# Staging buffers of the weight stream: fixed raw tiles with a fourth place in X's space, scratch rooms moved into X's space, and new unit orders

A Trainium2 kernel in Tile, reviewed for correctness before it was run.

## The reference

~~~python
import math
import jax, jax.numpy as jnp
from jax import lax
import numpy as np
D_MODEL = 2048
BATCH = 1
SEQ = 256
DEPTH = 1
HGRN_WIDTH = D_MODEL // 2
HGRN_HEAD_DIM = 128
HGRN_HEADS = HGRN_WIDTH // HGRN_HEAD_DIM
CHUNK = 64
ATTN_WIDTH = D_MODEL - HGRN_WIDTH
ATTN_HEAD_DIM = 128
ATTN_HEADS = ATTN_WIDTH // ATTN_HEAD_DIM
ATTN_KV_HEADS = 2
KV_WIDTH = ATTN_KV_HEADS * ATTN_HEAD_DIM
WINDOW = 128
ATTN_BLOCK = 128
KEY_SPAN = ATTN_BLOCK + 2 * WINDOW
REL_BUCKETS = 32
REL_MAX_DIST = 128
D_FF = 5632
EPS = 1e-6
NEG_INF = -1e30
IN_SPLITS = (HGRN_WIDTH, HGRN_WIDTH, HGRN_WIDTH, HGRN_WIDTH, HGRN_WIDTH, ATTN_WIDTH, KV_WIDTH, KV_WIDTH)
IN_COLS = sum(IN_SPLITS)
kernel_name = "hymba_hgrn2_swa_macaron_sandwich"
def rms_norm(x, gain):
    xf = x.astype(jnp.float32)
    y = xf * lax.rsqrt(jnp.mean(xf * xf, axis=-1, keepdims=True) + EPS)
    return (y * gain.astype(jnp.float32)).astype(x.dtype)
def swiglu(x, w_gate_up, w_down):
    gate, up = jnp.split(x @ w_gate_up, 2, axis=-1)
    return (jax.nn.silu(gate) * up) @ w_down
def hgrn_chunk_scan(q, k, v, log_f):
    b_, h_, l_, dk = q.shape
    dv = v.shape[-1]
    n = l_ // CHUNK
    q = q.reshape(b_, h_, n, CHUNK, dk)
    k = k.reshape(b_, h_, n, CHUNK, dk)
    log_f = log_f.reshape(b_, h_, n, CHUNK, dk)
    v = v.reshape(b_, h_, n, CHUNK, dv)
    cum = jnp.cumsum(log_f, axis=3)
    last = cum[:, :, :, -1:, :]
    q_dec = q * jnp.exp(cum)
    k_dec = k * jnp.exp(-cum)
    k_tail = k * jnp.exp(last - cum)
    lower = jnp.tril(jnp.ones((CHUNK, CHUNK), dtype=bool))
    scores = jnp.einsum('bhnck,bhnsk->bhncs', q_dec, k_dec)
    scores = jnp.where(lower, scores, 0.0)
    o_intra = jnp.einsum('bhncs,bhnsv->bhncv', scores, v)
    kv_chunk = jnp.einsum('bhnsk,bhnsv->bhnkv', k_tail, v)
    chunk_decay = jnp.exp(last[:, :, :, 0, :])
    def step(state, inp):
        kv_n, dec_n = inp
        return dec_n[..., None] * state + kv_n, state
    init = jnp.zeros((b_, h_, dk, dv), kv_chunk.dtype)
    _, prev = lax.scan(step, init, (jnp.moveaxis(kv_chunk, 2, 0), jnp.moveaxis(chunk_decay, 2, 0)))
    prev = jnp.moveaxis(prev, 0, 2)
    o_inter = jnp.einsum('bhnck,bhnkv->bhncv', q_dec, prev)
    return (o_intra + o_inter).reshape(b_, h_, l_, dv)
def hgrn2_mixer(q, i, f_fwd_logit, f_bwd_logit, g, lb_fwd, lb_bwd, out_gain):
    b_, l_, _ = q.shape
    def heads(t):
        return t.astype(jnp.float32).reshape(b_, l_, HGRN_HEADS, HGRN_HEAD_DIM).transpose(0, 2, 1, 3)
    qh, vh = heads(q), heads(i)
    def direction(f_logit, lb, flip):
        lb = lb.astype(jnp.float32).reshape(HGRN_HEADS, 1, HGRN_HEAD_DIM)
        f = lb + (1.0 - lb) * jax.nn.sigmoid(heads(f_logit))
        log_f, k = jnp.log(f), 1.0 - f
        qq, vv = qh, vh
        if flip:
            qq, vv, k, log_f = (jnp.flip(t, axis=2) for t in (qq, vv, k, log_f))
        o = hgrn_chunk_scan(qq, k, vv, log_f)
        return jnp.flip(o, axis=2) if flip else o
    o = direction(f_fwd_logit, lb_fwd, False) + direction(f_bwd_logit, lb_bwd, True)
    o = o.transpose(0, 2, 1, 3)
    o = o * lax.rsqrt(jnp.mean(o * o, axis=-1, keepdims=True) + EPS)
    o = o * out_gain.astype(jnp.float32).reshape(HGRN_HEADS, HGRN_HEAD_DIM)
    o = o.reshape(b_, l_, HGRN_WIDTH) * jax.nn.silu(g.astype(jnp.float32))
    return o.astype(q.dtype)
def t5_buckets(rel):
    nb = REL_BUCKETS // 2
    max_exact = nb // 2
    bucket = (rel > 0).astype(np.int32) * nb
    n = np.abs(rel)
    large = max_exact + (np.log(np.maximum(n, 1) / max_exact) / np.log(REL_MAX_DIST / max_exact)
                         * (nb - max_exact)).astype(np.int32)
    large = np.minimum(large, nb - 1)
    return bucket + np.where(n < max_exact, n, large).astype(np.int32)
def window_attention(q, k, v, sink, rel_table):
    b_, l_, _ = q.shape
    nb = l_ // ATTN_BLOCK
    grp = ATTN_HEADS // ATTN_KV_HEADS
    qb = q.reshape(b_, nb, ATTN_BLOCK, ATTN_KV_HEADS, grp, ATTN_HEAD_DIM)
    def band(t):
        tp = jnp.pad(t, ((0, 0), (WINDOW, WINDOW), (0, 0)))
        tp = tp.reshape(b_, nb + 2, ATTN_BLOCK, ATTN_KV_HEADS, ATTN_HEAD_DIM)
        return jnp.concatenate([tp[:, :-2], tp[:, 1:-1], tp[:, 2:]], axis=2)
    kb, vb = band(k), band(v)
    scores = jnp.einsum('bncxgd,bnsxd->bxgncs', qb, kb).astype(jnp.float32) / math.sqrt(ATTN_HEAD_DIM)
    c = np.arange(ATTN_BLOCK)[:, None]
    s = np.arange(KEY_SPAN)[None, :]
    rel = s - WINDOW - c
    bias = rel_table.astype(jnp.float32)[t5_buckets(rel)]
    bias = jnp.transpose(bias, (2, 0, 1)).reshape(ATTN_KV_HEADS, grp, 1, ATTN_BLOCK, KEY_SPAN)
    key_pos = np.arange(nb)[:, None, None] * ATTN_BLOCK - WINDOW + s[None]
    valid = (np.abs(rel)[None] <= WINDOW) & (key_pos >= 0) & (key_pos < l_)
    scores = jnp.where(valid, scores + bias, NEG_INF)
    sink_col = jnp.broadcast_to(sink.astype(jnp.float32).reshape(1, ATTN_KV_HEADS, grp, 1, 1, 1),
                                scores.shape[:-1] + (1,))
    probs = jax.nn.softmax(jnp.concatenate([scores, sink_col], axis=-1), axis=-1)[..., :KEY_SPAN]
    out = jnp.einsum('bxgncs,bnsxd->bncxgd', probs.astype(v.dtype), vb)
    return out.reshape(b_, l_, ATTN_WIDTH)
def setup_inputs(seed: int = 0) -> dict:
    key = jax.random.key(seed)
    ks = jax.random.split(key, 20)
    f32 = jnp.float32
    def w(k, shape, fan_in):
        return jax.random.normal(k, shape, f32) * fan_in ** -0.5
    def gain(k, shape):
        return 1.0 + 0.02 * jax.random.normal(k, shape, f32)
    return {
        "x": jax.random.normal(ks[0], (BATCH, SEQ, D_MODEL), f32),
        "pre_norm_ffn1": gain(ks[1], (DEPTH, D_MODEL)),
        "post_norm_ffn1": gain(ks[2], (DEPTH, D_MODEL)),
        "w_ffn1_gate_up": w(ks[3], (DEPTH, D_MODEL, 2 * D_FF), D_MODEL),
        "w_ffn1_down": w(ks[4], (DEPTH, D_FF, D_MODEL), D_FF),
        "pre_norm_mix": gain(ks[5], (DEPTH, D_MODEL)),
        "post_norm_mix": gain(ks[6], (DEPTH, D_MODEL)),
        "w_mix_in": w(ks[7], (DEPTH, D_MODEL, IN_COLS), D_MODEL),
        "hgrn_lower_bounds_fwd": 0.1 * jax.random.normal(ks[8], (DEPTH + 1, HGRN_WIDTH), f32),
        "hgrn_lower_bounds_bwd": 0.1 * jax.random.normal(ks[9], (DEPTH + 1, HGRN_WIDTH), f32),
        "hgrn_out_norm": gain(ks[10], (DEPTH, HGRN_WIDTH)),
        "attn_sink": 0.5 * jax.random.normal(ks[11], (DEPTH, ATTN_HEADS), f32),
        "w_mix_out": w(ks[12], (DEPTH, HGRN_WIDTH + ATTN_WIDTH, D_MODEL), HGRN_WIDTH + ATTN_WIDTH),
        "pre_norm_ffn2": gain(ks[13], (DEPTH, D_MODEL)),
        "post_norm_ffn2": gain(ks[14], (DEPTH, D_MODEL)),
        "w_ffn2_gate_up": w(ks[15], (DEPTH, D_MODEL, 2 * D_FF), D_MODEL),
        "w_ffn2_down": w(ks[16], (DEPTH, D_FF, D_MODEL), D_FF),
        "rel_bias_table": 0.5 * jax.random.normal(ks[17], (REL_BUCKETS, ATTN_HEADS), f32),
    }
def reference(x, pre_norm_ffn1, post_norm_ffn1, w_ffn1_gate_up, w_ffn1_down, pre_norm_mix,
              post_norm_mix, w_mix_in, hgrn_lower_bounds_fwd, hgrn_lower_bounds_bwd, hgrn_out_norm,
              attn_sink, w_mix_out, pre_norm_ffn2, post_norm_ffn2, w_ffn2_gate_up, w_ffn2_down,
              rel_bias_table):
    lb_fwd_all = jnp.cumsum(jax.nn.softmax(hgrn_lower_bounds_fwd.astype(jnp.float32), axis=0), axis=0)
    lb_bwd_all = jnp.cumsum(jax.nn.softmax(hgrn_lower_bounds_bwd.astype(jnp.float32), axis=0), axis=0)
    split_at = np.cumsum(IN_SPLITS)[:-1].tolist()
    for layer in range(DEPTH):
        ff = swiglu(rms_norm(x, pre_norm_ffn1[layer]), w_ffn1_gate_up[layer], w_ffn1_down[layer])
        x = x + 0.5 * rms_norm(ff, post_norm_ffn1[layer])
        h = rms_norm(x, pre_norm_mix[layer])
        q_h, i_h, f_fwd, f_bwd, g_h, q_a, k_a, v_a = jnp.split(h @ w_mix_in[layer], split_at, axis=-1)
        y_h = hgrn2_mixer(q_h, i_h, f_fwd, f_bwd, g_h, lb_fwd_all[layer], lb_bwd_all[layer],
                          hgrn_out_norm[layer])
        y_a = window_attention(q_a, k_a, v_a, attn_sink[layer], rel_bias_table)
        mixed = jnp.concatenate([y_h.astype(x.dtype), y_a.astype(x.dtype)], axis=-1) @ w_mix_out[layer]
        x = x + rms_norm(mixed, post_norm_mix[layer])
        ff = swiglu(rms_norm(x, pre_norm_ffn2[layer]), w_ffn2_gate_up[layer], w_ffn2_down[layer])
        x = x + 0.5 * rms_norm(ff, post_norm_ffn2[layer])
    return x
_drawn_inputs = setup_inputs
def setup_inputs(seed=0):
    import zlib
    import numpy as np
    out = dict(_drawn_inputs(seed))
    spreads = {}
    factors = {'post_norm_ffn1': 3.557,
     'post_norm_mix': 3.98,
     'hgrn_out_norm': 11.974,
     'attn_sink': 86.2,
     'pre_norm_ffn2': 17.918,
     'post_norm_ffn2': 96.523,
     'rel_bias_table': 2.712}
    for name, (base, spread) in spreads.items():
        noise = np.random.default_rng([zlib.crc32(name.encode()), seed]).standard_normal(out[name].shape)
        drawn = base * np.exp(spread * noise) if base else spread * noise
        out[name] = __import__('jax').numpy.asarray(drawn.astype(out[name].dtype))
    for name, factor in factors.items():
        out[name] = (out[name] * factor).astype(out[name].dtype)
    return out
~~~

## The kernel before

This version passed the check below.

Parts that the change does not touch are left out, as marked.

~~~python
import math
from contextlib import ExitStack
import numpy as np
import concourse.bass as bass
import concourse.tile as tile
from concourse import mybir
from concourse.masks import make_identity
from concourse._compat import with_exitstack
F32 = mybir.dt.float32
F32R = mybir.dt.float32r
U8 = mybir.dt.uint8
I32 = mybir.dt.int32
BF16 = mybir.dt.bfloat16
AF = mybir.ActivationFunctionType
ALU = mybir.AluOpType
AX = mybir.AxisListType
P = 128
D = 2048
T = 256
DFF = 5632
KT = D // P
EPS = 1e-6
NEG = -1e30
CHUNK = 64
HEADS = 8
HD = 128
WINDOW = 128
REL_BUCKETS = 32
REL_MAX_DIST = 128
REL_W = 512
@with_exitstack
def hymba_layer_kernel(
    ctx: ExitStack,
    tc: tile.TileContext,
    x: bass.AP,
# ... lines 36 to 54 left out
    trimask: bass.AP,
    out: bass.AP,
):
    nc = tc.nc
    const = ctx.enter_context(tc.tile_pool(name="const", bufs=1))
    xp = ctx.enter_context(tc.tile_pool(name="xp", bufs=1))
    rawp = ctx.enter_context(tc.tile_pool(name="rawp", bufs=3))
    hip = ctx.enter_context(tc.tile_pool(name="hip", bufs=5))
    lop = ctx.enter_context(tc.tile_pool(name="lop", bufs=5))
    psum = ctx.enter_context(tc.tile_pool(name="psum", bufs=4, space=bass.MemoryType.PSUM))
    dram = ctx.enter_context(tc.tile_pool(name="dram", bufs=1, space=bass.MemoryType.DRAM))
    uid = [0]
    def nm(s):
        uid[0] += 1
        return f"{s}_{uid[0]}"
    def pa():
        return psum.tile([P, 512], F32, tag="pa", name=nm("pa"))
    def pb():
        return psum.tile([P, 512], F32, tag="pb", name=nm("pb"))
    def new_X():
        return xp.tile([P, 2, D], F32, tag="X", name=nm("X"))
# ... lines 76 to 79 left out
    warm = const.tile([P, 4], F32, tag="warm", name="warm")
    nc.vector.memset(warm, 0.0)
    nc.scalar.activation(warm, warm, AF.Silu)
    ident = const.tile([P, P], F32, tag="ident", name="ident")
    make_identity(nc, ident)
    ones = const.tile([P, P], F32, tag="ones", name="ones")
    nc.vector.memset(ones, 1.0)
    mhalf = const.tile([P, 4], F32, tag="mhalf", name="mhalf")
    nc.vector.memset(mhalf, -0.5)
    stat = ctx.enter_context(tc.tile_pool(name="stat", bufs=4))
    stat.tile([P, 104], F32, tag="line", name="line", bufs=1)
    def to_columns(srcs, tag, eng):
        rows = const.tile([P, P], F32, tag="rows", name=nm("rows"))
        r0 = 0
        for src in srcs:
            n = src.shape[0] // P
            eng.dma_start(rows[r0 : r0 + n, :], src.rearrange("(j p) -> j p", p=P))
            r0 += n
        cols = const.tile([P, r0], F32, tag=tag, name=tag)
        ps = pb()
        nc.tensor.transpose(ps[:, :r0], rows[:r0, :], ident[:r0, :r0])
        nc.vector.tensor_copy(cols, ps[:, :r0])
        return cols
    idle = stat.tile([P, 512], BF16, tag="jk", name="idle", bufs=1)
    nc.vector.memset(idle, 0.0)
    def busy(n):
        bank = pb()
        for i in range(n):
            nc.tensor.matmul(bank, idle[:, 0:P], idle, start=(i == 0), stop=(i == n - 1))
    busy(5)
    gain1 = to_columns([pre_norm_ffn1[0]], "gain1", nc.sync)
    load_x(0, 0)
    busy(2)
    R = const.tile([P, T], F32, tag="R", name="R")
    scales = const.tile([P, 8], F32, tag="scales", name="scales")
    rs2, two, rest = (scales[:, 2 * i : 2 * i + 2] for i in range(3))
    def load(src, between=None):
        raw = rawp.tile([P, 2048], F32, tag="raw", name=nm("raw"))
        if len(src.shape) == 4:
            dst = raw.rearrange("p (a n b) -> p a n b", a=src.shape[1], n=src.shape[2])
            parts = [(dst[:, a], src[:, a]) for a in range(src.shape[1])]
        else:
            parts = [(raw.rearrange("p (a b) -> p a b", a=src.shape[1]), src)]
        for i, (to, of) in enumerate(parts):
            if i and between:
                between()
            nc.sync.dma_start(to, of)
        return raw
    def split_load(src, hp=hip, lp=lop, between=None, middle=None):
        return split(load(src, between), hp, lp, middle)
    def split(raw, hp=hip, lp=lop, middle=None):
        hs, ls = [], []
        for i in range(2):
            if i and middle:
                middle()
            h, l = split_half(raw, i, hp, lp)
            hs.append(h)
            ls.append(l)
        return hs, ls
    def split_half(raw, i, hp=hip, lp=lop):
        part = raw[:, i * 1024 : (i + 1) * 1024]
        h = hp.tile([P, 1024], F32R, tag="h", name=nm("h"))
        l = lp.tile([P, 1024], F32R, tag="l", name=nm("l"))
        split_act(h, l, part)
        return h, l
    def split_act(hi, lo, src):
        nc.scalar.copy(hi, src)
        nc.vector.tensor_tensor(lo, src, hi.bitcast(F32), ALU.subtract)
    def rsqrt_of(ssq, scale, eps):
        tot = stat.tile([P, 1], F32, tag="tot", name=nm("tot"))
        nc.vector.tensor_reduce(tot, ssq, axis=AX.X, op=ALU.add)
        v = stat.tile([P, 1], F32, tag="v", name=nm("v"))
        nc.vector.tensor_scalar(v, tot, scale, eps, ALU.mult, ALU.add)
        r = stat.tile([P, 1], F32, tag="r", name=nm("r"))
        nc.gpsimd.tensor_tensor(r, v, mhalf[:, 0:1], ALU.pow)
        return r
    far = {}
    shim = ctx.enter_context(tc.tile_pool(name="shim", bufs=1, side="right"))
    shim.tile([P, 104], F32, tag="shim", name="shim")
    def open_far(bufs):
        far["cm"] = tc.tile_pool(name=nm("far"), bufs=bufs, side="right", reuse_waits="tile")
# ... lines 161 to 163 left out
    def new_xt():
        open_far(2)
        return [far["pool"].tile([P, 8, 2, T], F32R, tag="xt", name=nm("xt")) for _ in range(2)]
    def turn(m, q):
        bank = pa() if m == 0 else pb()
        for j in range(4):
            k = q * 4 + j
            nc.tensor.transpose(
                bank[:, j * P : (j + 1) * P], res["X"][:, m, k * P : (k + 1) * P], ident
            )
        return bank
    last = {}
    def take_views(m, q, gain, xt, bank, js=range(4)):
        for j in js:
            k = q * 4 + j
            src = bank[:, j * P : (j + 1) * P]
            hi, lo = (xt[k // 8][:, k % 8, i, m * P : (m + 1) * P] for i in range(2))
            yield src, gain[:, k : k + 1], hi, lo
    def take_hi(*a):
        for src, g, hi, lo in take_views(*a):
            last["act"] = nc.scalar.mul(hi, src, g)
    def take_lo(*a):
        for src, g, hi, lo in take_views(*a):
            nc.vector.scalar_tensor_tensor(
                lo, src, g, hi.bitcast(F32), ALU.mult, ALU.subtract
            )
    def take(*a):
# ... lines 191 to 195 left out
    def pre_stats_now():
        for m in range(2):
            ssq = stat.tile([P, 4], F32, tag="ssq", name=nm("ssq"))
            for q in range(4):
                jk = stat.tile([P, 512], BF16, tag="jk", name=nm("jk"), bufs=1)
# ... lines 201 to 210 left out
    def spread(factor=rs2):
        ps = pb()
        for m in range(2):
            dg = stat.tile([P, P], F32, tag="dg", name=nm("dg"), bufs=2)
# ... lines 215 to 227 left out
    def proj_T(*a, **kw):
        for _ in proj_T_pieces(*a, **kw):
            pass
    def proj_T_pieces(w, c0, xt, slot, khs=(0, 1), parts=None):
        for i, kh in enumerate(khs):
            hs, ls = parts[i] if parts else chunk_T(w, c0, kh)
            def weights(t, kk, f):
                o = (kk % 4) * 256 + f * P
                return t[kk // 4][:, o : o + P]
            def big(kk, f):
                k = kh * 8 + kk
                nc.tensor.matmul(
                    slot[f], weights(hs, kk, f), xcol(xt, k), start=(k == 0), stop=(k == KT - 1)
                )
            def small(kk, f):
# ... lines 243 to 249 left out
            pairs = [(kk, f) for kk in range(8) for f in range(2)]
            held = 2 if kh == 1 else 0
            steps = [(big, at) for at in pairs[: 16 - held]]
            steps += [(small, at) for at in pairs]
            steps += [(big, at) for at in pairs[16 - held :]]
            for n, (products, at) in enumerate(steps):
                products(*at)
                if n % 4 == 3:
                    yield
    class LeadN:
        def __init__(self, w, c0, slot):
            self.w, self.c0, self.slot = w, c0, slot
        def load(self):
            raws = [load(source_N(self.w, self.c0, 512, kc)) for kc in range(2)]
            self.parts = [split(raws[0]), ([], [])]
            self.late = raws[1]
        def more(self, i):
# ... lines 267 to 301 left out
    class Blocks:
        AHEAD = False
        ahead = None
        def __init__(self, tiles, sums):
            self.tiles, self.sums = tiles, sums
        def begin(self, order, c=None):
            self.order, self.pos, self.seen = order, 0, {}
            self.c = c or [[pa(), pa()], [pb(), pb()]]
# ... lines 310 to 316 left out
            for i in range(4):
                self.of["p", i] = 3 * some
                self.of["c", i // 2, i % 2] = 6 * plain + (3 * some if i < 3 else 0)
        def bank(self, at):
            return self.p[at[1]] if at[0] == "p" else self.c[at[1]][at[2]]
        def three(self, at, ah, al, h, l):
# ... lines 323 to 339 left out
        def one_block(self):
            return (
                p.tile([P, 1024], F32R, tag=t, name=nm(t))[:, 0:512]
                for p, t in ((hip, "h"), (lop, "l"))
            )
        def seven(self, u, aside=None):
            self.left_early(u)
            raw = load(self.source(u))
            if aside:
                aside()
            b11, b12, b21, b22 = (raw[:, i * 512 : (i + 1) * 512] for i in range(4))
            four = raw.rearrange("p (i c) -> p i c", i=4)
            h, l = self.one_block()
            split_act(h, l, b11)
            nc.vector.tensor_tensor(
                four[:, 0:2], four[:, 0::3], four[:, 1:2].to_broadcast([P, 2, 512]), ALU.add
            )
            lower = split_half(raw, 1)
            nc.vector.tensor_tensor(b22, b11, b22, ALU.add)
            upper = split_half(raw, 0)
            nc.vector.tensor_tensor(b21, b22, b21, ALU.add)
            if aside:
                aside()
            last = split_half(raw, 1)
            if not self.p:
                self.p = [pa(), pa(), pb(), pb()]
            a, w = self.tiles[u], self.left_sums(u)
            def lhs(k, m):
# ... lines 368 to 398 left out
        def begin_next(self):
            if len(self.ahead) == 1:
                self.ahead.append(load(self.source(self.ahead[0])))
            else:
                self.ahead += split_half(self.ahead[1], 0)
        def work(self, upto):
            while self.pos < upto:
                u = self.order[self.pos]
                if u in self.sums:
                    v = self.order[self.pos + 1]
                    if self.AHEAD and v not in self.sums and self.pos + 1 < upto:
                        self.ahead = [v]
                        self.seven(u, self.begin_next)
                    else:
                        self.seven(u)
                else:
                    if self.ahead:
                        _, raw, h, l = self.ahead
                        self.ahead = None
                        hs, ls = zip((h, l), split_half(raw, 1))
                    else:
                        hs, ls = split_load(self.source(u))
                    if self.pos == self.after + 1:
# ... lines 422 to 428 left out
    class Pairs(Blocks):
        HELD = 2
        AHEAD = True
        def __init__(self, w, orders, tiles, sums, room, gain_src, stored=False):
            super().__init__(tiles, sums)
            self.stored, self.left = stored, {}
            self.w, self.orders = w, orders
            self.room, self.post, self.gain_src = room, None, gain_src
            self.ssq = [
                stat.tile([P, 4], F32, tag="ssqr", name=nm("ssqr"), bufs=2) for _ in range(2)
# ... lines 439 to 442 left out
        def run(self, now):
            self.now = now
            self.begin(self.orders[now])
        def source(self, u):
            src = self.w[u * 2 * P : (u + 1) * 2 * P, self.now * 1024 : (self.now + 1) * 1024]
            return src.rearrange("(k p) c -> p k c", p=P)
        def left_sums(self, u):
            if u in self.left:
                return self.left.pop(u)
            w = far["pool"].tile(
                [P, 4, 2, P], F32R, tag="sp", name=nm("sp"), bufs=4 if self.stored else 2
            )
            if self.stored:
                nc.sync.dma_start(w.bitcast(F32), self.sums[u])
            else:
                split_act(w[:, :, 0, :], w[:, :, 1, :], self.sums[u])
            return w
        def left_early(self, u):
            if self.stored:
                self.left[u] = self.left_sums(u)
        def one_block(self):
            return (
                far["pool"].tile([P, 512], F32R, tag=t, name=nm(t)) for t in ("ha", "la")
            )
        def half_gain(self, pool):
            pg = pool.tile([P, 1024], F32, tag="pg", name=nm("pg"), bufs=1)
            cs = slice(self.now * 1024, (self.now + 1) * 1024)
            nc.sync.dma_start(pg, self.gain_src[0:1, cs].broadcast_to([P, 1024]))
            self.pg = pg
        def folded(self):
            if self.now == 0:
                wide = self.room.tile([P, 2, 512], F32, tag="sp", name=nm("y"), bufs=2)
                y = [
                    [
                        self.room.tile([P, 512], F32, tag="z", name=nm("y")),
                        self.room.tile([P, 512], F32, tag="s", name=nm("y")),
                    ],
                    [wide[:, i, :] for i in range(2)],
                ]
            else:
                t = self.post.tile([P, 2, 2, 512], F32, tag="tmp", name=nm("y"), bufs=1)
                y = [[t[:, m, n, :] for n in range(2)] for m in range(2)]
            for m in range(2):
                for n in range(2):
                    self.y[m, 2 * self.now + n] = y[m][n]
            return y
        def squares(self, m, n):
            jk = stat.tile([P, 512], BF16, tag="jk", name=nm("jk"), bufs=1)
# ... lines 491 to 493 left out
            )
        def gains(self, m, n, dst=None):
            if dst is None:
                dst = self.y[m, 2 * self.now + n]
            nc.vector.tensor_tensor(
                dst, self.c[m][n], self.pg[:, n * 512 : (n + 1) * 512], ALU.mult
            )
        def first_run(self):
            self.work(len(self.orders[0]))
            for m in range(2):
                for n in range(2):
# ... lines 505 to 507 left out
        def finish(self, mul, post, new_x=None, gain=None, lead=None):
            order = self.orders[1]
            n_order = len(order)
            self.post = post
            self.work(n_order - self.HELD)
            held = []
            for u in order[n_order - self.HELD :]:
                held.append((u, *split_load(self.source(u), hp=post, lp=post)))
            close_far()
            self.half_gain(post)
            if new_x:
                new_x()
            X = res["X"]
            if lead:
                lead.load()
            r = [None, None]
            y = self.y
            def products(m, n, part):
# ... lines 526 to 539 left out
            def update_aside(m, q):
                sl = slice(q * 512, (q + 1) * 512)
                nc.scalar.mul(y[m, q], y[m, q], r[m])
                nc.gpsimd.tensor_tensor(X[:, m, sl], X[:, m, sl], y[m, q], ALU.add)
            ordered = {mybir.EngineType.PE, mybir.EngineType.DVE, mybir.EngineType.Activation}
            every = slice(None)
            if gain is None:
# ... lines 547 to 549 left out
                def in_place(n):
                    gains(1, n, dst=self.c[1][n])
                    y[1, 2 + n] = self.c[1][n]
                with tc.manual_schedule(engines=ordered):
# ... lines 554 to 576 left out
            banks = {}
            def turned(m, q):
                banks[m, q] = turn(m, q)
            def hi(m, q):
# ... lines 581 to 583 left out
            with tc.manual_schedule(engines=ordered):
# ... lines 585 to 597 left out
                def took(m, q):
                    hi(m, q)
                    lo(m, q)
                turned(0, 0)
                took(0, 0)
                products(1, 1, slice(3, None))
                turned(0, 1)
                squares(1, 1)
                took(0, 1)
# ... lines 607 to 611 left out
                next(first)
                turned(1, 0)
                took(1, 0)
                gains(1, 1)
                next(first)
                turned(1, 1)
                took(1, 1)
                for _ in first:
                    pass
                for m, q in ((0, 2), (1, 2), (0, 3), (1, 3)):
                    update(m, q)
                    next(second)
                    turned(m, q)
                    took(m, q)
                for _ in second:
                    pass
            return xt
    def post_pool():
        return tc.tile_pool(name=nm("post"), bufs=4, reuse_waits="tile")
# ... lines 631 to 636 left out
    NG = DFF // 512
    NU = DFF // 256
    LATE = 8
    MIXED_IN = (1, 3, 5)
    MIXED = (*range(0, 18, 2), 20, 21)
    def pair_of(xt, u):
        return xt[u // 4][:, u % 4 * 2 : u % 4 * 2 + 2]
    class Gated(Blocks):
        def __init__(self, w, c):
            super().__init__({}, {})
            self.w = w.rearrange("(k p) (n c) -> p k n c", p=P, n=2)
            self.group(0, c)
        def group(self, g, c=None):
            self.g = g
            self.begin(range(KT // 2), c)
        def source(self, u):
            return self.w[:, 2 * u : 2 * u + 2, :, self.g * 512 : (self.g + 1) * 512]
        def left_sums(self, u):
            return self.sums[u]
        def see(self, xt):
            for u in range(KT // 2):
                self.tiles[u] = pair_of(xt, u)
        def load(self):
            raws = [load(self.source(u)) for u in range(2)]
            self.parts = [split(raws[0]), ([], [])]
            self.late = raws[1]
        def more(self, i):
            for part, of in zip(self.parts[1], split_half(self.late, i)):
                part.append(of)
        def piece(self, u, k, m):
            for n in range(2):
                self.plain(u, *self.parts[u], m, n, k)
        def pieces(self, m, xt):
            self.see(xt)
# ... lines 671 to 675 left out
    def ffn(gated, w_dn, post_gain, again, gain=None, lead=None, aside=None):
        with ExitStack() as st:
            work = st.enter_context(tc.tile_pool(name=nm("wk"), bufs=1, reuse_waits="tile"))
            late = st.enter_context(tc.tile_pool(name=nm("hl"), bufs=LATE, reuse_waits="tile"))
            early_cm = tc.tile_pool(name=nm("he"), bufs=NU - LATE, reuse_waits="tile")
            early = early_cm.__enter__()
            hts, sums = [], {}
            rooms = []
            def room_for(tag):
                return work.tile([P, 512], F32, tag=tag, name=nm(tag))
            def where_X_was(i):
                if not rooms:
                    t = xp.tile([P, 4, 1024], F32R, tag="X", name=nm("rooms"))
                    rooms.extend(t[:, i] for i in range(4))
                return rooms[i]
            def even(u):
                x = gated.tiles[u].rearrange("p k i t -> p (k i) t")
                nc.vector.tensor_tensor(
                    x, x.bitcast(F32), R[:, None, :].to_broadcast([P, 4, T]), ALU.mult
                )
                if u in MIXED_IN:
                    x = gated.tiles[u].bitcast(F32)
                    whole = room_for("z").rearrange("p (k t) -> p k t", k=2)
                    nc.vector.tensor_tensor(whole, x[:, :, 0, :], x[:, :, 1, :], ALU.add)
                    ws = sums_of(whole, room_for("s").rearrange("p (j t) -> p j t", j=4))
                    if MIXED_IN.index(u) == 2:
                        w = where_X_was(1).rearrange("p (j i t) -> p j i t", j=4, i=2)
                    else:
                        w = work.tile([P, 4, 2, P], F32R, tag="sp", name=nm("xs"), bufs=2)
                    split_act(w[:, :, 0, :], w[:, :, 1, :], ws)
                    gated.sums[u] = w
            def folded():
                a, b = room_for("z"), room_for("s")
                return [[a, b], [a, b]]
            gated.folded = folded
            def units(c, scale):
                zs = []
                for m in range(2):
                    z = room_for("zs"[m])
                    nc.scalar.activation(z, c[m][0], AF.Silu, scale=scale[:, m : m + 1])
                    nc.vector.scalar_tensor_tensor(
                        z, c[m][1], scale[:, m : m + 1], z, ALU.mult, ALU.mult
                    )
                    zs.append(z)
                yield
                for j in range(2):
                    bank = (pa, pb)[j]()
                    for i in range(2):
                        for m in range(2):
                            o = i * T + m * P
                            k = 2 * j + i
                            nc.tensor.transpose(
                                bank[:, o : o + P], zs[m][:, k * P : (k + 1) * P], ident
                            )
                    g = len(hts)
                    u = bank.rearrange("p (k t) -> p k t", k=2)
                    if g in MIXED:
                        u = room_for("z").rearrange("p (k t) -> p k t", k=2)
                        nc.scalar.copy(u.rearrange("p k t -> p (k t)"), bank)
                    pool = early if g < NU - LATE else late
                    ht = pool.tile([P, 2, 2, T], F32R, tag="ht", name=nm("ht"))
                    split_act(ht[:, :, 0, :], ht[:, :, 1, :], u)
                    hts.append(ht)
                    if g in MIXED:
                        ws = sums_of(u, room_for("s").rearrange("p (j t) -> p j t", j=4))
                        w = where_X_was(0).rearrange("p (j i t) -> p j i t", j=4, i=2)
                        split_act(w[:, :, 0, :], w[:, :, 1, :], ws)
                        sums[g] = dram.tile([P, 4, 2, P], F32, tag=f"ss{g}", name=nm("ss"))
                        nc.gpsimd.dma_start(sums[g], w.bitcast(F32))
                yield
            pre_stats()
            waiting = None
            for g in range(NG):
                if g:
                    gated.group(g)
                for u in range(gated.pos, KT // 2):
                    gated.work(u + 1)
                    if g == 0:
                        if u == 4:
                            power_and_rest()
                            spread(two)
                        for done in {4: (0, 1, 2), 5: (3, 4), 6: (5, 6), 7: (7,)}.get(u, ()):
                            even(done)
                        if u == 5 and aside:
                            aside()
                    if waiting and u == 0:
                        next(waiting)
                waiting = units(gated.c, rest if g else rs2)
                next(waiting)
            close_far()
            orders = [
                [1, 3, 0, 5, 2, 4, 7, 6, 8, 9, 10, 11, 12, 13, 14, 15, 16, 20, 17, 21, 18, 19],
                [1, 0, 2, 3, 4, 5, 6, 14, 7, 8, 9, 10, 16, 11, 12, 13, 20, 21, 15, 17, 18, 19],
            ]
            sums.update((u, None) for u in MIXED if u not in sums)
            rows = Pairs(w_dn, orders, hts, sums, work, post_gain, stored=True)
            rows.half_gain(far["pool"])
            rows.work(1)
            next(waiting)
            rows.first_run()
            rows.work(NU - 4)
            early_cm.__exit__(None, None, None)
            post = st.enter_context(post_pool())
            return rows.finish(
                mul=0.5, post=post, new_x=again, gain=gain and gain(), lead=lead
            )
    def two_banks():
        return [[pa(), pa()], [pb(), pb()]]
    gated = Gated(w_ffn1_gate_up[0], two_banks())
    xt = new_xt()
    gated.see(xt)
    with tc.manual_schedule():
        banks = {}
        def turned(*at):
            banks[at] = turn(*at)
        def taken(m, q, js=range(4)):
            take(m, q, gain1, xt, banks[m, q], js)
        raw = rawp.tile([P, 2048], F32, tag="raw", name=nm("raw"))
        first = gated.source(0)
        def arrive(i):
            nc.sync.dma_start(raw[:, i * 512 : (i + 1) * 512], first[:, i // 2, i % 2])
        h, l = (
            p.tile([P, 1024], F32R, tag=t, name=nm(t)) for p, t in ((hip, "h"), (lop, "l"))
        )
        def half(i):
            cs = slice(i * 512, (i + 1) * 512)
            split_act(h[:, cs], l[:, cs], raw[:, cs])
        def piece(m, n):
            gated.plain(0, [h], [l], m, n, 0)
# ... lines 805 to 813 left out
        load_x(1, 2, 2)
        raws.append(load(gated.source(2)))
        turned(0, 0)
        taken(0, 0, [0])
        busy(3)
        half(0)
        taken(0, 0, [1, 2, 3])
        turned(1, 0)
        piece(0, 0)
        taken(1, 0, [0])
# ... lines 824 to 826 left out
        piece(1, 1)
        hs, ls = zip((h, l), split_half(raw, 1))
        gated.parts = {0: (hs, ls)}
        taken(1, 0, [1, 2, 3])
        gated.piece(0, 1, 0)
        gated.piece(0, 1, 1)
        gated.parts[1] = split(raws[0])
        turned(0, 1)
        turned(1, 1)
        taken(0, 1)
        taken(1, 1)
        for k in range(2):
            for m in range(2):
                gated.piece(1, k, m)
        gated.parts[2] = split(raws[1])
        for k in range(2):
            for m in range(2):
                gated.piece(2, k, m)
                turned(m, 2 + k)
        for q in (2, 3):
            for m in range(2):
                taken(m, q)
        gated.pos = 3
    later = {}
    def spread_bias():
        tab = stat.tile([REL_BUCKETS, HEADS], F32, tag="tab", name="tab", bufs=1)
        nc.gpsimd.dma_start(tab, rel_bias_table)
        rows = rawp.tile([P, 2048], F32, tag="raw", name="bias_rows")
        oh = rows[0:REL_BUCKETS, 0:REL_W]
        ng = rows[0:HEADS, REL_W : 2 * REL_W]
        vec = rows[0:HEADS, 2 * REL_W : 3 * REL_W]
        nc.gpsimd.dma_start(oh, onehot)
        nc.gpsimd.dma_start(ng, negwin)
        bps = pb()
        nc.tensor.matmul(bps[0:HEADS, :], tab, oh, start=True, stop=True)
        nc.vector.tensor_tensor(vec, bps[0:HEADS, :], ng, ALU.add)
        row = dram.tile([HEADS, REL_W], F32, tag="row", name="row")
        nc.gpsimd.dma_start(row, vec)
        later["flat"] = row.rearrange("a r -> (a r)")
    def other_vectors():
        spread_bias()
        later["cols"] = to_columns(
# ... lines 869 to 877 left out
            "cols",
            nc.gpsimd,
        )
    def again_from(src):
        def again():
            res["X"] = new_X()
            for m in range(2):
                nc.sync.dma_start(res["X"][:, m, :], src[m * P : (m + 1) * P, :])
        return again
    vbanks = [pa(), pa()]
    xt = ffn(
        gated,
# ... lines 890 to 898 left out
    with ExitStack() as s2:
        keepy = s2.enter_context(tc.tile_pool(name="keepy", bufs=1, reuse_waits="tile"))
        mid_cm = tc.tile_pool(name="mid", bufs=1, reuse_waits="tile")
        mid = mid_cm.__enter__()
        scanm = mid.tile([P, 512], BF16, tag="scanm", name="scanm")
        nc.gpsimd.memset(scanm, 1.0)
        sv = scanm.rearrange("p (n c) -> p n c", c=P)
        nc.gpsimd.memset(sv[:, :, 0:1], 0.0)
        trif = mid.tile([P, 512], F32, tag="q", name="trif")
        nc.sync.dma_start(trif, trimask)
        tri = mid.tile([P, 512], U8, tag="tri", name="tri")
        nc.gpsimd.tensor_copy(tri, trif)
        sink = mid.tile([P, HEADS], F32, tag="sink", name="sink")
        nc.sync.dma_start(sink, attn_sink[0:1, :].broadcast_to([P, HEADS]))
        lbm = mid.tile([P, 16], F32, tag="lbm", name="lbm")
        e0 = mid.tile([P, 16], F32, tag="e0", name="e0")
        e1 = mid.tile([P, 16], F32, tag="e1", name="e1")
        lb = mid.tile([P, 16], F32, tag="lb", name="lb")
        oml = mid.tile([P, 16], F32, tag="oml", name="oml")
# ... lines 918 to 929 left out
        vh = mid.tile([P, 2, 1024], F32, tag="vh", name="vh")
        for cg in range(2):
            sl = [pa(), pa()] if cg else vbanks
            if cg == 0:
                pre_stats()
                with tc.issue_after(last["rs2"].ins):
                    lower_bounds()
            proj_N(w_in, 1024 + cg * 512, 512, xt, sl, k0=0 if cg else 8)
            for m in range(2):
                nc.scalar.mul(
# ... lines 940 to 942 left out
        def side_step(pieces=1):
            wait[0] -= pieces
            while side and wait[0] <= 0:
                n = next(side[0], None)
                if n is None:
                    side.pop(0)
                else:
                    wait[0] = n
        def side_finish(gen):
            while gen in side:
                side_step(100)
        def headpair(c0, tag, bufs=1, aside=None, backwards=False):
            sl = [pa(), pa()]
            for i, _ in enumerate(proj_T_pieces(w_in, c0, xt, sl)):
                if i == 8 and aside:
                    aside()
                side_step()
            z = mid.tile([P, 2, T], F32, tag=tag, name=nm(tag), bufs=bufs)
            halves_sum(z, sl)
            if backwards:
                y = mid.tile([P, 2, T], F32, tag="ot", name=nm(tag), bufs=2)
# ... lines 964 to 974 left out
        va = mid.tile([P, 2, 256], F32, tag="va", name="va")
        sl = [pa(), pa()]
        proj_N(w_in, 6400, 256, xt, sl)
        for m in range(2):
            nc.scalar.mul(va[:, m, :], sl[m][:, :256], rs2[:, m : m + 1])
        keep = [mid.tile([P, 2, 2, P], F32, tag=f"keep{j}", name=f"keep{j}") for j in range(2)]
        for t in keep:
            nc.gpsimd.memset(t, 0.0)
        yt = [None] * 8
        ysums = {}
        LAG_AT, LAG_NORM, LAG_SOFTMAX, LAG_LAST, LAG_PT = 3, 7, 22, 14, 4
        def hgrn_dir(hp, z, q, d):
# ... lines 987 to 991 left out
            k = mid.tile([P, 2, T], F32, tag="k", name=nm("k"))
# ... lines 993 to 995 left out
            cum = mid.tile([P, 512], F32, tag=f"cum{d}", name=nm("cum"))
# ... lines 997 to 1004 left out
            dm = mid.tile([P, 512], F32, tag="dm", name=nm("dm"))
# ... lines 1006 to 1009 left out
            qd = mid.tile([P, 512], F32, tag=f"qd{d}", name=nm("qd"))
            nc.scalar.activation(qd, dm, AF.Exp)
            kd = mid.tile([P, 512], F32, tag=f"kd{d}", name=nm("kd"))
# ... lines 1013 to 1017 left out
            kx = mid.tile([P, 2, P], F32, tag=f"kx{d}", name=nm("kx"))
            qx = mid.tile([P, 2, P], F32, tag=f"qx{d}", name=nm("qx"))
# ... lines 1020 to 1031 left out
        def hgrn_heads(hp, fw, bw, ot):
            ats = []
            for j in range(2):
# ... lines 1035 to 1050 left out
                at = mid.tile([P, 4, P], F32, tag="at", name=nm("at"), bufs=2)
# ... lines 1052 to 1070 left out
            on = mid.tile([P, 2, 2, P], F32, tag="on", name=nm("on"))
            nc.scalar.activation(on, o4, AF.Square)
            ssq = stat.tile([P, 4], F32, tag="ssq", name=nm("ssqo"))
# ... lines 1074 to 1077 left out
            rr = stat.tile([P, 4], F32, tag="rr", name=nm("rr"))
# ... lines 1079 to 1090 left out
        def gated(hp, ot, gen):
            g = headpair(4096 + hp * 256, "g")
            side_finish(gen)
            sg = mid.tile([P, 2, T], F32, tag="on", name=nm("sg"))
# ... lines 1095 to 1101 left out
            t = keepy.tile([P, 2, 2, T], F32R, tag=f"yt{hp}", name=nm("yh"))
# ... lines 1103 to 1107 left out
        def attention(hp, q):
            kv = hp // 2
            sc = mid.tile([P, 4, T], F32, tag="sc", name=nm("sc"))
            for j in range(2):
                h = hp * 2 + j
                bias = mid.tile([P, 2, T], F32, tag="bias", name=nm("bias"))
# ... lines 1114 to 1134 left out
            mx = stat.tile([P, 4], F32, tag="mx", name=nm("mx"))
            nc.vector.tensor_reduce(mx, sc, axis=AX.X, op=ALU.max)
            es = stat.tile([P, 4], F32, tag="es", name=nm("es"))
# ... lines 1138 to 1154 left out
            sm = stat.tile([P, 4], F32, tag="sm", name=nm("sm"))
# ... lines 1156 to 1165 left out
            pt = mid.tile([P, 2, 2, T], F32, tag="sc", name=nm("pt"))
# ... lines 1167 to 1189 left out
            t = keepy.tile([P, 2, 2, T], F32R, tag=f"yt{4 + hp}", name=nm("ya"))
            a = av.rearrange("p (j t) -> p j t", j=2)
            if hp < 2:
                a = mid.tile([P, 2, T], F32, tag="bias", name=nm("av"))
                nc.scalar.copy(a.rearrange("p j t -> p (j t)"), av)
                room = keepy.tile([P, 4, P], F32, tag=f"sy{hp}", name=nm("sy"))
# ... lines 1196 to 1200 left out
        for hp in range(4):
# ... lines 1202 to 1213 left out
            ot = mid.tile([P, 2, T], F32, tag="ot", name=nm("ot"), bufs=2)
# ... lines 1215 to 1224 left out
        yroom = s2.enter_context(tc.tile_pool(name="yroom", bufs=1, reuse_waits="tile"))
# ... lines 1226 to 1232 left out
    kept = dram.tile([T, D], F32, tag="kept", name="kept")
# ... lines 1234 to 1258 left out
_INS = [
# ... lines 1260 to 1278 left out
_OUTS = [((1, T, D), "float32")]
def kernel(**inputs):
# ... lines 1281 to 1289 left out
    for name, a in data.items():
        arrays[f"in_{name}_dram"] = a
        args.append(nc.dram_tensor(f"in_{name}_dram", a.shape, _mybir.dt.from_np(a.dtype), kind="ExternalInput").ap())
    for i, (shape, dtype) in enumerate(_OUTS):
        dt = _mybir.dt.from_np(_np.dtype(dtype))
        args.append(nc.dram_tensor(f"out_{i}_dram", shape, dt, kind="ExternalOutput").ap())
# ... lines 1296 to 1301 left out
~~~

## The change

The weight stream gets three fixed staging tiles that rotate, plus a fourth place in the space X leaves free while a feed-forward block runs. To pay for it, the scratch rooms `z` and `s` also move into X's space, and the sums of the mixed units and the folded outputs share a three-slot `sp` tag. Loads of three-dimensional sources are cut in two so that each half can be split as it lands. Mixed and plain units come in new orders.

~~~diff
--- before.py
+++ after.py
@@ -57,9 +57,9 @@
 ):
     nc = tc.nc
     const = ctx.enter_context(tc.tile_pool(name="const", bufs=1))
     xp = ctx.enter_context(tc.tile_pool(name="xp", bufs=1))
-    rawp = ctx.enter_context(tc.tile_pool(name="rawp", bufs=3))
+    rawp = ctx.enter_context(tc.tile_pool(name="rawp", bufs=1))
     hip = ctx.enter_context(tc.tile_pool(name="hip", bufs=5))
     lop = ctx.enter_context(tc.tile_pool(name="lop", bufs=5))
     psum = ctx.enter_context(tc.tile_pool(name="psum", bufs=4, space=bass.MemoryType.PSUM))
     dram = ctx.enter_context(tc.tile_pool(name="dram", bufs=1, space=bass.MemoryType.DRAM))
@@ -112,15 +112,22 @@
     busy(2)
     R = const.tile([P, T], F32, tag="R", name="R")
     scales = const.tile([P, 8], F32, tag="scales", name="scales")
     rs2, two, rest = (scales[:, 2 * i : 2 * i + 2] for i in range(3))
+    raw_places = [rawp.tile([P, 2048], F32, tag=f"raw{i}", name=f"raw{i}") for i in range(3)]
+    own_raws = list(raw_places)
+    def new_raw():
+        raw_places.append(raw_places.pop(0))
+        return raw_places[-1]
     def load(src, between=None):
-        raw = rawp.tile([P, 2048], F32, tag="raw", name=nm("raw"))
+        raw = new_raw()
         if len(src.shape) == 4:
             dst = raw.rearrange("p (a n b) -> p a n b", a=src.shape[1], n=src.shape[2])
             parts = [(dst[:, a], src[:, a]) for a in range(src.shape[1])]
         else:
-            parts = [(raw.rearrange("p (a b) -> p a b", a=src.shape[1]), src)]
+            n = src.shape[1]
+            dst = raw.rearrange("p (a b) -> p a b", a=n)
+            parts = [(dst[:, a : a + n // 2], src[:, a : a + n // 2]) for a in (0, n // 2)]
         for i, (to, of) in enumerate(parts):
             if i and between:
                 between()
             nc.sync.dma_start(to, of)
@@ -470,16 +477,13 @@
             nc.sync.dma_start(pg, self.gain_src[0:1, cs].broadcast_to([P, 1024]))
             self.pg = pg
         def folded(self):
             if self.now == 0:
-                wide = self.room.tile([P, 2, 512], F32, tag="sp", name=nm("y"), bufs=2)
-                y = [
-                    [
-                        self.room.tile([P, 512], F32, tag="z", name=nm("y")),
-                        self.room.tile([P, 512], F32, tag="s", name=nm("y")),
-                    ],
-                    [wide[:, i, :] for i in range(2)],
+                wide = [
+                    self.room.tile([P, 2, 512], F32, tag="sp", name=nm("y"), bufs=3)
+                    for _ in range(2)
                 ]
+                y = [[t[:, i, :] for i in range(2)] for t in wide]
             else:
                 t = self.post.tile([P, 2, 2, 512], F32, tag="tmp", name=nm("y"), bufs=1)
                 y = [[t[:, m, n, :] for n in range(2)] for m in range(2)]
             for m in range(2):
@@ -515,8 +519,9 @@
                 held.append((u, *split_load(self.source(u), hp=post, lp=post)))
             close_far()
             self.half_gain(post)
             if new_x:
+                raw_places[:] = [r for r in raw_places if r in own_raws]
                 new_x()
             X = res["X"]
             if lead:
                 lead.load()
@@ -647,9 +652,9 @@
             self.w = w.rearrange("(k p) (n c) -> p k n c", p=P, n=2)
             self.group(0, c)
         def group(self, g, c=None):
             self.g = g
-            self.begin(range(KT // 2), c)
+            self.begin([0, 2, 1, 4, 3, 5, 6, 7] if g == 1 else range(KT // 2), c)
         def source(self, u):
             return self.w[:, 2 * u : 2 * u + 2, :, self.g * 512 : (self.g + 1) * 512]
         def left_sums(self, u):
             return self.sums[u]
@@ -681,13 +686,14 @@
             early = early_cm.__enter__()
             hts, sums = [], {}
             rooms = []
             def room_for(tag):
-                return work.tile([P, 512], F32, tag=tag, name=nm(tag))
+                o = "zs".index(tag) * 512
+                return where_X_was(1)[:, o : o + 512]
             def where_X_was(i):
                 if not rooms:
-                    t = xp.tile([P, 4, 1024], F32R, tag="X", name=nm("rooms"))
-                    rooms.extend(t[:, i] for i in range(4))
+                    t = xp.tile([P, 4, 1024], F32, tag="X", name=nm("rooms"))
+                    rooms.extend([t[:, 0], t[:, 1], t[:, 2:4].rearrange("p a b -> p (a b)")])
                 return rooms[i]
             def even(u):
                 x = gated.tiles[u].rearrange("p k i t -> p (k i) t")
                 nc.vector.tensor_tensor(
@@ -697,12 +703,9 @@
                     x = gated.tiles[u].bitcast(F32)
                     whole = room_for("z").rearrange("p (k t) -> p k t", k=2)
                     nc.vector.tensor_tensor(whole, x[:, :, 0, :], x[:, :, 1, :], ALU.add)
                     ws = sums_of(whole, room_for("s").rearrange("p (j t) -> p j t", j=4))
-                    if MIXED_IN.index(u) == 2:
-                        w = where_X_was(1).rearrange("p (j i t) -> p j i t", j=4, i=2)
-                    else:
-                        w = work.tile([P, 4, 2, P], F32R, tag="sp", name=nm("xs"), bufs=2)
+                    w = work.tile([P, 4, 2, P], F32R, tag="sp", name=nm("xs"), bufs=3)
                     split_act(w[:, :, 0, :], w[:, :, 1, :], ws)
                     gated.sums[u] = w
             def folded():
                 a, b = room_for("z"), room_for("s")
@@ -717,17 +720,18 @@
                         z, c[m][1], scale[:, m : m + 1], z, ALU.mult, ALU.mult
                     )
                     zs.append(z)
                 yield
-                for j in range(2):
-                    bank = (pa, pb)[j]()
+                turned = [pa(), pb()]
+                for j, bank in enumerate(turned):
                     for i in range(2):
                         for m in range(2):
                             o = i * T + m * P
                             k = 2 * j + i
                             nc.tensor.transpose(
                                 bank[:, o : o + P], zs[m][:, k * P : (k + 1) * P], ident
                             )
+                for bank in turned:
                     g = len(hts)
                     u = bank.rearrange("p (k t) -> p k t", k=2)
                     if g in MIXED:
                         u = room_for("z").rearrange("p (k t) -> p k t", k=2)
@@ -738,11 +742,11 @@
                     hts.append(ht)
                     if g in MIXED:
                         ws = sums_of(u, room_for("s").rearrange("p (j t) -> p j t", j=4))
                         w = where_X_was(0).rearrange("p (j i t) -> p j i t", j=4, i=2)
-                        split_act(w[:, :, 0, :], w[:, :, 1, :], ws)
+                        split_act(w[:, :, 0, :].bitcast(F32R), w[:, :, 1, :].bitcast(F32R), ws)
                         sums[g] = dram.tile([P, 4, 2, P], F32, tag=f"ss{g}", name=nm("ss"))
-                        nc.gpsimd.dma_start(sums[g], w.bitcast(F32))
+                        nc.gpsimd.dma_start(sums[g], w)
                 yield
             pre_stats()
             waiting = None
             for g in range(NG):
@@ -757,15 +761,17 @@
                         for done in {4: (0, 1, 2), 5: (3, 4), 6: (5, 6), 7: (7,)}.get(u, ()):
                             even(done)
                         if u == 5 and aside:
                             aside()
+                        if u == 6:
+                            raw_places.append(where_X_was(2))
                     if waiting and u == 0:
                         next(waiting)
                 waiting = units(gated.c, rest if g else rs2)
                 next(waiting)
             close_far()
             orders = [
-                [1, 3, 0, 5, 2, 4, 7, 6, 8, 9, 10, 11, 12, 13, 14, 15, 16, 20, 17, 21, 18, 19],
+                [1, 3, 0, 5, 2, 7, 4, 9, 6, 11, 8, 10, 13, 12, 15, 14, 16, 17, 20, 21, 18, 19],
                 [1, 0, 2, 3, 4, 5, 6, 14, 7, 8, 9, 10, 16, 11, 12, 13, 20, 21, 15, 17, 18, 19],
             ]
             sums.update((u, None) for u in MIXED if u not in sums)
             rows = Pairs(w_dn, orders, hts, sums, work, post_gain, stored=True)
@@ -789,9 +795,9 @@
         def turned(*at):
             banks[at] = turn(*at)
         def taken(m, q, js=range(4)):
             take(m, q, gain1, xt, banks[m, q], js)
-        raw = rawp.tile([P, 2048], F32, tag="raw", name=nm("raw"))
+        raw = new_raw()
         first = gated.source(0)
         def arrive(i):
             nc.sync.dma_start(raw[:, i * 512 : (i + 1) * 512], first[:, i // 2, i % 2])
         h, l = (
@@ -850,9 +856,9 @@
     later = {}
     def spread_bias():
         tab = stat.tile([REL_BUCKETS, HEADS], F32, tag="tab", name="tab", bufs=1)
         nc.gpsimd.dma_start(tab, rel_bias_table)
-        rows = rawp.tile([P, 2048], F32, tag="raw", name="bias_rows")
+        rows = new_raw()
         oh = rows[0:REL_BUCKETS, 0:REL_W]
         ng = rows[0:HEADS, REL_W : 2 * REL_W]
         vec = rows[0:HEADS, 2 * REL_W : 3 * REL_W]
         nc.gpsimd.dma_start(oh, onehot)
~~~

## The check

The check is the build for the chip, then a run in the instruction-level simulator with its race detector on. The run must end, and the outputs must be finite and agree with the reference within bounds. The ways it can end:

A. it passes
B. a data race: two accesses to the same memory (SBUF, PSUM or DRAM) that nothing orders, a PSUM bank conflict among them
C. a semaphore race: a wait that different increments can meet, or an increment or clear that is not ordered with a wait and can change what the wait sees
D. deadlock or hang: instructions wait on each other for ever, whether the build finds the cycle, the simulator stops, or the run times out
E. NaN or inf turns up in an output or on the way
F. wrong values: finite, but they differ from the reference by more than the check allows
G. a read of memory that was never written or still holds another tile's data, or an access out of bounds
H. the build refuses the kernel: no space, an operand or instruction that the hardware rules do not allow, or a check of the builder such as low-precision accumulation
I. the chip stops the program with an error

## The review, before the run

**Raw places (highest risk).** The old pool renamed each raw tile, so code could hold a raw across later loads. Now `raw_places.append(raw_places.pop(0))` returns the same memory every third call, and a raw still unread at that point would be overwritten in program order. Holders, counted:
- The opening section takes `raw`, `raws[0]` and `raws[1]`: three, all split before `gated.pos = 3`.
- `LeadN.load` and `Gated.load` take two loads, split one and keep `late`. No further load is visible before `more`.
- `seven` with `begin_next` holds two: its own raw and the one ahead. The following plain unit consumes the latter before loading again.
- The held units go through `split_load`, so they are read at once.
- `spread_bias` uses `rows` at once. Its outgoing DMA is an ordinary tracked read before the next load.

The maximum is three, so three places suffice. Reuse is ordered by tracked WAR on the same tile.

**X's space.** `where_X_was` now first writes at `even(1)` (u == 4, group 0), earlier than before. X's visible readers, the turns and `pre_stats()`, come earlier in the code. The rooms are 0..1023 for `w`, 1024..2047 for `z` and `s`, and 2048..4095 for the raw: disjoint, 4096 floats in all, the size of X.

The fourth place enters at `if u == 6` and is filtered out just before `new_x()`. `lead.load()` comes after the filter, so no access to the rooms tile follows the new X. The filter keeps the same Python objects, so `in own_raws` finds them by identity. The second feed-forward block builds its own `rooms` and appends again.

**z and s without renaming.** `units` keeps `zs` in both rooms across a `yield`. The only work on units in the gap is `gated.work(1)`, or `rows.work(1)` after the last group. Neither reaches the fold, which for groups 1 to 10 falls at position 7.

The old loop would now overwrite `zs[0]` through `room_for("z")` before the second bank's transposes. The new code issues all eight transposes first (`for j, bank in enumerate(turned)`), which closes that. `even` and the gated `folded` use the rooms as short temporaries, and `folded` shared a and b across m before too.

**sp tag.** Three sums (units 1, 3, 5) stay through group 10 in three slots. `Pairs.folded` then takes two slots after those readers finish. Bytes: before, 512+512+2×1024 floats; now 3×1024. The same holds for `yroom`. Raw storage stays at 3×2048.

**PSUM.** There are four `pa` and four `pb` banks. `turned` takes one of each, as before, and per-tag order is unchanged. Old c, new c, turned and p banks follow one another with releases that wait on nothing later.

**Orders.** The new `orders[0]` is a permutation of 0..21. Its last mixed unit is at position 19, followed by plain 18, as before. Units 20 and 21 come after `next(waiting)`. Group 1's order has its last mixed unit at position 5. Accumulation counts come from set sizes, so start and stop flags still match.

**Shapes and dtypes.** Three-dimensional sources have n = 2, 4 or 8, so `n // 2` splits exactly and matches `split_half`. Room 0 is F32 and the split writes through `.bitcast(F32R)`, so the bytes equal the old ones. The DMA to `sums[g]` is F32 to F32, with no cast; the Trainium skill's page on DMA confines casting DMAs to the GpSimd queue, and none arises here.

**Numerics.** Only the order of fp32 sums changes.

**Least trusted.** The fixed raw rotation against hidden callers: `proj_N`, `chunk_T`, and any caller passing `between`, which now fires for three-dimensional sources too. Second is where the second block stores X to `kept`, relative to the earlier first write of the rooms. Nothing visible breaks either.

Chances: A 82%, B 3%, C 1%, D 4%, E 1%, F 4%, G 2%, H 3%, I 0%.
Forecast: A.

## The result

The version passed the check. It also gave the right result on a Trainium2 chip.

## An earlier try

An earlier version of this change deadlocked:

~~~text
DeadlockException: Deadlock detected!
Tile X_975_5794 (needed by I-5795, InstDMACopy from kernel.py::890) is waiting for a slot of tag 'X' of pool 'xp' (bufs=1); all of that tag's slots are held by rooms_66_473.
If the tiles on a line above must be live at the same time, raise bufs= for their tag or give some of them another tag.
  line 1301, in kernel: with _tile.TileContext(nc) as tc:
~~~

From that version to this one:

~~~diff
--- before.py
+++ after.py
@@ -107,22 +107,23 @@
         for i in range(n):
             nc.tensor.matmul(bank, idle[:, 0:P], idle, start=(i == 0), stop=(i == n - 1))
     busy(5)
     gain1 = to_columns([pre_norm_ffn1[0]], "gain1", nc.sync)
     load_x(0, 0)
     busy(2)
     R = const.tile([P, T], F32, tag="R", name="R")
     scales = const.tile([P, 8], F32, tag="scales", name="scales")
     rs2, two, rest = (scales[:, 2 * i : 2 * i + 2] for i in range(3))
-    raws = [rawp.tile([P, 2048], F32, tag=f"raw{i}", name=f"raw{i}") for i in range(3)]
+    raw_places = [rawp.tile([P, 2048], F32, tag=f"raw{i}", name=f"raw{i}") for i in range(3)]
+    own_raws = list(raw_places)
     def new_raw():
-        raws.append(raws.pop(0))
-        return raws[-1]
+        raw_places.append(raw_places.pop(0))
+        return raw_places[-1]
     def load(src, between=None):
         raw = new_raw()
         if len(src.shape) == 4:
             dst = raw.rearrange("p (a n b) -> p a n b", a=src.shape[1], n=src.shape[2])
             parts = [(dst[:, a], src[:, a]) for a in range(src.shape[1])]
         else:
             n = src.shape[1]
             dst = raw.rearrange("p (a b) -> p a b", a=n)
             parts = [(dst[:, a : a + n // 2], src[:, a : a + n // 2]) for a in (0, n // 2)]
@@ -513,19 +514,19 @@
             n_order = len(order)
             self.post = post
             self.work(n_order - self.HELD)
             held = []
             for u in order[n_order - self.HELD :]:
                 held.append((u, *split_load(self.source(u), hp=post, lp=post)))
             close_far()
             self.half_gain(post)
             if new_x:
-                raws.pop()
+                raw_places[:] = [r for r in raw_places if r in own_raws]
                 new_x()
             X = res["X"]
             if lead:
                 lead.load()
             r = [None, None]
             y = self.y
             def products(m, n, part):
                 for u, k, hs, ls in [
                     (u, k, hs, ls) for u, hs, ls in held for k in range(2)
@@ -756,19 +757,19 @@
                     if g == 0:
                         if u == 4:
                             power_and_rest()
                             spread(two)
                         for done in {4: (0, 1, 2), 5: (3, 4), 6: (5, 6), 7: (7,)}.get(u, ()):
                             even(done)
                         if u == 5 and aside:
                             aside()
                         if u == 6:
-                            raws.append(where_X_was(2))
+                            raw_places.append(where_X_was(2))
                     if waiting and u == 0:
                         next(waiting)
                 waiting = units(gated.c, rest if g else rs2)
                 next(waiting)
             close_far()
             orders = [
                 [1, 3, 0, 5, 2, 7, 4, 9, 6, 11, 8, 10, 13, 12, 15, 14, 16, 17, 20, 21, 18, 19],
                 [1, 0, 2, 3, 4, 5, 6, 14, 7, 8, 9, 10, 16, 11, 12, 13, 20, 21, 15, 17, 18, 19],
             ]
~~~

## Which parts matter

Each of these was run through the same check:

- the change without its part at lines 122 to 519 (from `parts = [(raw.rearrange("p (a b) -> p a b", a=src.shape[1]), src)]`) of the kernel before: was refused by the build ("AssertionError: In a pool, same tags must have the same bufs, align_bytes and offset, but bufs 2 != 3 or align_bytes 32 != 32 or offset None != None for sp /   line 507, in first_run: self.work(len(self.orders[0])) /   line 427, in work: self.fold()")
- the change without its part at lines 701 to 730 (from `if MIXED_IN.index(u) == 2:`) of the kernel before: was refused by the build ("AssertionError: matmul: lhsT has dtype dt.float32 and rhs dt.float32r; when either input is float32 or float32r both must have the same dtype (the compiler back end fails NEFF generation with NCC_IBIR034 "Mixing of 32-bit and non-32-bit Matmult inputs not supported"); tensor_copy one operand into a tile of the other's dtype /   line 758, in ffn: gated.work(u + 1) /   line 420, in work: self.seven(u)")

## Why

The riskiest place is the handover of X's one slot (`xp`, `bufs=1`). In code order the `rooms` tile comes first: it is first written in `even(1)` at `u == 4` of group 0. The new X comes later, in `new_x()` inside `finish`. X therefore waits for rooms to be released, which needs every access to rooms to be finished, those written after `new_x()` included.

The shown version keeps all of them before it. The held loads are split as they are loaded, through `split_load(self.source(u), hp=post, lp=post)`. Then `raw_places[:] = [r for r in raw_places if r in own_raws]` drops the fourth place, and `lead.load()` comes after that.

The earlier try had `raws.pop()` there and deadlocked, with X waiting on a slot held by `rooms_66_473`. `pop()` removes the place handed out last. Count the visible loads after the append at `u == 6`: one in group 0, 80 in groups 1 to 10, and 44 in the two runs of 22 units, which makes 125. With four places, rooms would be handed out at load 124, and with the three entries that the second slip below would leave, at load 123, so at load 125 the last place is another one either way. Rooms stayed in the list, and later loads could go into it. The filter does not depend on position.

The earlier try seems to have had a second slip. The opening uses `raws` too (`raws.append(load(gated.source(2)))`, `split(raws[0])`), and its binding is in left-out lines. If it is bound in the kernel function, as the uses suggest, it replaced the list that `new_raw` rotates. With one entry in it, sources 1 and 2 would have landed in the same tile. `raw_places` removes the clash. The two corrections were not run apart. The link by which a later access to rooms waited on X is not shown either.

`Pairs.folded` matters for the same handover. Its `y` tiles live on in `finish` past `new_x()`. Those for m = 0 used to sit in the `z` and `s` tiles of `work` (those for m = 1 were in `sp` already), and `z` and `s` are now in X's space. Putting both pairs in `tag="sp"` with `bufs=3` keeps them out of X's slot. Leaving out the part that holds this change was refused by the build with `bufs 2 != 3`, because `xs` already asks for three. That run stops before it can test the filter or the halved loads in the same part.

Sums of units 1, 3 and 5 hold three `sp` slots through group 10, and `folded` takes two later. The run without lines 701 to 730 kept `where_X_was(1)` for the sums of unit 5. That space is now F32 and the build refused the matmul. It would also have put those sums on top of `z` and `s`.

In `units`, `zs` occupies `z` and `s` until all eight transposes have read it. `for j, bank in enumerate(turned)` finishes them before `room_for("z")` is written again. The old loop could have copied the first bank over `zs[0]` before the second bank read it, giving finite wrong values; this was not run alone.

Three own places suffice because the visible callers hold at most three unread raws, in the opening. Reuse of a place is ordered by Tile's tracked dependencies. Left-out callers are covered by the passing runs as a whole, not by this count.

## On a chip

The version also gave the right result on a Trainium2 chip, so the values are not left open for that run. Whether the fourth place and the new orders save time there rests on nothing shown.

## The review in hindsight

The forecast was right. The deciding step was "The fourth place enters at `if u == 6` and is filtered out just before `new_x()`", followed by the check that `lead.load()` comes after the filter. The earlier try deadlocked at this handover.

There is one flaw in the ranking. The review put the rotation against hidden callers first and the store to `kept` second, and did not list the handover of X's slot from rooms to the new X among the doubtful places. The closing of that place was also thin. "Pairs.folded then takes two slots after those readers finish" counts slots, but does not say that `y` outlives `new_x()` and so could not stay in the `z` and `s` rooms. Reading `finish`, where `update_aside` after `new_x()` adds `y[m, q]` to the new X, points to it, though the calls for quarters 0 and 1 are in left-out lines.

## What to carry to other kernels

When a view of a tile from a one-slot tag is lent to a rotating list, check that it leaves the list by identity before the next tile of that tag is written. Counting the rotations shows whether a `pop()` takes the right entry. Check also that every result that lives past that write has moved out of the lent space. When a tag's `bufs` or a shared room's dtype changes, follow every other user of it: in the runs above the build refused a mixed `bufs` and a float32 operand beside a float32r one.
